# A change to a kernel

A Trainium2 kernel in raw Bass. Each change is traced through the code before it is run; then its result is given, and at the end why.

## The inputs

From the reference program:

~~~python
D_MODEL = 2048
BATCH = 1
SEQ = 256
DEPTH = 2
EPS = 1e-6
NEG = -1e30
QB = 128
MLA_HEADS = 8
MLA_Q_RANK = 384
MLA_KV_RANK = 128
MLA_NOPE = 64
MLA_ROPE = 32
MLA_V = 64
MLA_QK = MLA_NOPE + MLA_ROPE
ROPE_THETA = 10000.0
DIL_HEADS = 12
DIL_HD = 64
DIL_W = DIL_HEADS * DIL_HD
DIL_PATTERNS = ((128, 1), (512, 4), (2048, 16))
N_BUCKETS = 32
BUCKET_MAX_DIST = 1024
ML_HEADS = 4
ML_HD = 192
ML_W = ML_HEADS * ML_HD
ML_CONV = 5
ML_CHUNK = 128
ML_F_BIAS_LO = 3.0
ML_F_BIAS_HI = 6.0
N_GROUPS = 4
EXPERTS_PER_GROUP = 4
N_EXPERTS = N_GROUPS * EXPERTS_PER_GROUP
MOE_TOPK = 2
D_EXPERT = 512
IN_SIZES = (MLA_Q_RANK, MLA_KV_RANK, MLA_ROPE, DIL_W, DIL_W, DIL_W, ML_W, ML_W, ML_W, 4 * ML_HEADS)
C_IN = sum(IN_SIZES)
D_MIX = MLA_HEADS * MLA_V + DIL_W + ML_W
kernel_name = 'hybrid_mla_dilated_mlstm_hmoe_encoder'
~~~

The reference program's inputs, by name, type and shape:

~~~text
x: float32 [1, 256, 2048]
positions: int32 [1, 256]
rel_bias: float32 [32, 12]
norm_mix: float32 [2, 2048]
w_in: float32 [2, 2048, 5168]
mla_norm_cq: float32 [2, 384]
mla_w_uq: float32 [2, 384, 768]
mla_norm_ckv: float32 [2, 128]
mla_w_ukv: float32 [2, 128, 1024]
mla_q_norm: float32 [2, 96]
mla_k_norm: float32 [2, 96]
dil_q_norm: float32 [2, 64]
dil_k_norm: float32 [2, 64]
ml_conv_w: float32 [2, 5, 768]
ml_conv_b: float32 [2, 768]
ml_w_q: float32 [2, 4, 192, 192]
ml_w_k: float32 [2, 4, 192, 192]
ml_gate_bias: float32 [2, 2, 2, 4]
ml_out_norm: float32 [2, 768]
w_out: float32 [2, 2048, 2048]
norm_ffn: float32 [2, 2048]
router_group_w: float32 [2, 2048, 4]
router_group_b: float32 [2, 4]
router_expert_w: float32 [2, 2048, 16]
router_expert_b: float32 [2, 16]
moe_w_gate: float32 [2, 16, 2048, 512]
moe_w_up: float32 [2, 16, 2048, 512]
moe_w_down: float32 [2, 16, 512, 2048]
~~~

## The kernel

This version passes the check below. Parts that the changes do not touch are left out, as marked.

~~~python
from contextlib import ExitStack
import numpy as np
import concourse.bass as bass
from concourse import mybir
F32 = mybir.dt.float32
I32 = mybir.dt.int32
ALU = mybir.AluOpType
ACT = mybir.ActivationFunctionType
AX = mybir.AxisListType.X
P = 128
S = 256
NT = S // P
D = 2048
KT = D // P
DEPTH = 2
# ... lines 16 to 25 left out
H_M, HD_M, TAPS = 4, 192, 5
# ... lines 27 to 31 left out
NE = NG * EPG
CAP = 64
NE_PAD = NE + 2
CAP_T = CAP // NT
# ... lines 36 to 50 left out
CH = 256
# ... lines 52 to 76 left out
H_TOP = HD_M - P
# ... lines 78 to 83 left out
K_ID, K_FLIP, K_MASK = 0, P, 2 * P
# ... lines 85 to 114 left out
class Uses:
    def __init__(self, n):
        self.n, self.at = n, {}
        self.count = {"pre": [0] * n, "layer": [0] * n}
        self.part = "pre"
    def once(self, name, r):
        c = self.count[self.part]
        self.at[name] = (self.part, r, c[r])
        c[r] += 1
    def where(self, name):
        return self.at[name][1]
    def before(self, name, l=0):
        part, r, k = self.at[name]
# ... lines 128 to 134 stand in the diff
N_BPAIR = N_OUT // 2
TOKENS_EARLY, TOKENS_LATE = (0, 1), (4, 5, 2, 6, 3, 7)
K_B = KT - K_A
HB = K_B // 2
HALF_B = HB * CH
N_APAIR = N_OUT // 2
# ... lines 141 to 146 stand in the diff
    homes = [{(k, p): p * KT + k for k in range(KT) for p in range(2)}]
    for q in range(1, N_QUAD):
        left = [[homes[-1][k, p] for k in range(KT)] for p in range(2)]
# ... lines 150 to 152 left out
def plan_banks():
# ... lines 154 to 167 left out
    for d in range(2):
        b.once(f"rows{d}", 6 + d)
# ... lines 170 to 207 left out
    for j, bank in zip(TOKENS_EARLY + TOKENS_LATE, (2, 3, 4, 2, 3, 4, 0, 1)):
# ... lines 209 to 212 left out
        b.once(f"gx{n}_0", 4 + n % 4)
    for i in range(NE // 2):
        b.once(f"g0_{i}", 0)
# ... lines 216 to 221 stand in the diff
                b.once(f"gx{n}_{quad}", 4 + n % 4)
        b.once(f"u1_{i}", 3)
# ... lines 224 to 234 stand in the diff
    b.once(f"dy4_{NE // 2 - 1}", 4)
    for k in range(KT // 2):
        b.once(f"sc{k}_{NE // 2 - 1}", LAST_BANKS[k])
# ... lines 238 to 243 left out
    if at in MLA_AT:
# ... lines 245 to 317 left out
def build(nc, a, consts, onehot, lncount, out):
    with ExitStack() as ctx:
# ... lines 320 to 324 left out
        X = sb("X", [P, KT, S])
# ... lines 326 to 328 left out
        K = sb("K", [P, N_CONST])
# ... lines 330 to 356 left out
        ps = ctx.enter_context(nc.psum_tensor("ps", [P, 8, 512], F32))
# ... lines 358 to 363 left out
        ident, flip = K[:, K_ID:K_ID + P], K[:, K_FLIP:K_FLIP + P]
# ... lines 365 to 371 left out
        xtok = prf[:, 0:NT * D].rearrange("p (t d) -> p t d", t=NT)
        at = KT * S
        tri = prf[:, at:at + P]
        Sw = prf[0:2 * CAP, at + 704:at + 704 + S]
# ... lines 376 to 379 left out
        Y = probf[0:2 * CAP, 0:D]
# ... lines 381 to 436 left out
        def parts_of(h):
            lo, hi = h * HD_M, (h + 1) * HD_M
# ... lines 439 to 451 left out
        halves_in = {f"{n}{j}": sem(f"halves_in_{n}{j}") for n in ("g0", "u0", "g1", "u1", "dn0", "dn1") for j in range(2)}
# ... lines 453 to 462 left out
        def after(name, l, j=0, i=None, stride=0):
# ... lines 464 to 475 left out
        def bank(name):
            return ps[:, BANKS.where(name), :]
        def ready(name, l=0):
            return psum_full[BANKS.where(name)], BANKS.before(name, l) + 1
        def freed(name, l=0):
            return psum_free[BANKS.where(name)], BANKS.before(name, l)
        def copied(name, l=0):
            return psum_free[BANKS.where(name)], BANKS.before(name, l) + 1
        def made(name):
            return psum_full[BANKS.where(name)], 1
        def read(name):
            return psum_free[BANKS.where(name)], 1
# ... lines 488 to 538 left out
        def _(sp):
            sp.dma_start(par[:, :, :], a["params"]).then_inc(par_in, 16)
            def load_x(q):
                sp.dma_start(X[:, 4 * q:4 * q + 4, :], a["x_t"][:, 4 * q:4 * q + 4, :]).then_inc(x_in[q], 16)
            def load(name, l, src, width=SLOT):
                due = empty(name, l)
                if due:
                    sp.wait_ge(*due)
                sp.dma_start(slot(name)[:, 0:width], src).then_inc(slot_full[SLOTS.where(name)], 16)
            def load_gate(j, l):
                load(f"g0{j}_0", l, a["moe_w_gate"][l, j, 0])
            for l in range(DEPTH):
                due, part = empty("c0", l), KT // 4 * LAT[0][1]
                if due:
                    sp.wait_ge(*due)
                for q in range(4):
                    if l == 0:
                        load_x(q)
                    sp.dma_start(slot("c0")[:, q * part:(q + 1) * part], a["w_lat0"][l][:, q * part:(q + 1) * part]).then_inc(
                        c0_in[q] if q < 3 else slot_full[SLOTS.where("c0")], 16)
                if l:
                    sp.wait_ge(*ready(f"sc0_{NE // 2 - 1}", l - 1))
# ... lines 561 to 570 left out
                for j in range(N_OUT):
                    if j == 5:
                        sp.wait_ge(*copied(f"do{H_D // 2 - 1}", l))
                        sp.dma_start(w_rt.rearrange("p k c -> p (k c)"), a["w_router"][l]).then_inc(rw_in, 16)
# ... lines 575 to 583 left out
                def load_piece(reader, q):
# ... lines 585 to 587 left out
                    sp.wait_ge(*(ready(f"{reader}_0", l) if last else after(f"{reader}_piece", l, q)))
                    for name, src in source.items():
                        if IN_PIECES[name] == reader:
                            sp.dma_start(slot(name)[:, q * n:(q + 1) * n], src[:, q * n:(q + 1) * n]).then_inc(
                                slot_full[SLOTS.where(name)] if last else pieces_in[name], 16)
                def load_halves(n, w):
                    for lo, hi in ((0, 2), (2, 3), (3, 4)) if n in ("u1", "dn1") else ((0, 2), (2, 4)):
                        for j in range(2):
                            name = f"{n}{j}_{NE // 2 - 1}"
                            if lo == 0:
                                sp.wait_ge(*empty(name, l))
                            part = slice(lo * (SLOT // 4), hi * (SLOT // 4))
                            sp.dma_start(slot(name)[:, part], w[j][:, part]).then_inc(
                                halves_in[f"{n}{j}"] if lo == 0 else slot_full[SLOTS.where(name)] if hi == 4 else third_in[f"{n}{j}"], 16)
                for i in range(NE // 2 - 1):
# ... lines 603 to 611 left out
                    if i == 0:
                        load(EARLY, l, gate[l, 1, 1])
                        for q in range(4):
                            load_piece("g0", q)
                            load_piece("u0", q)
# ... lines 617 to 620 left out
                for n, w, half in (("g0", gate, 0), ("u0", up, 0), ("g1", gate, 1), ("u1", up, 1), ("dn0", down, 0), ("dn1", down, 1)):
# ... lines 622 to 624 left out
                wait_alone(sp, *after("flags", l))
                runs, due = sweep_due(sp)
                with sp.If(due > 0):
                    with sp.Fori(0, NE) as e:
                        sp.wait_ge(sweep_dve, runs * SWEEP_DVE + 4 + e * 2)
                        for n, (w, half) in enumerate(SWEEP_BLOCKS):
# ... lines 631 to 637 stand in the diff
        def _(pool):
            pool.wait_ge(x_in[3], 16)
            pool.dma_start(K[:, :], consts).then_inc(const_in, 16)
# ... lines 641 to 652 left out
            for l in range(DEPTH):
                if l:
                    for k in range(KT // 2):
                        pool.wait_ge(*copied(f"sc{k}_{NE // 2 - 1}", l - 1))
                    pool.dma_start(x_dram, X[:, :, :]).then_inc(x_out, 16)
# ... lines 658 to 676 left out
                pool.dma_start(X[:, :, :], x_dram if l else a["x_t"]).then_inc(x_back, 16)
# ... lines 678 to 680 left out
            pool.wait_ge(x_back, 16 * DEPTH)
            pool.wait_ge(bias_out, 32 + 16 * (DEPTH - 1))
        @block.tensor
        def _(pe):
            def mm(o, lhsT, rhs, start=True, stop=True):
                return pe.matmul(o, lhsT, rhs, start=start, stop=stop, skip_group_check=True)
# ... lines 687 to 691 left out
            def project(name, l, w, t):
                if t == 0:
                    pe.wait_ge(*freed(name, l))
# ... lines 695 to 697 left out
                if t == NT - 1:
                    last.then_inc(*made(name))
            def attention(kind, pairs, s, l):
                if s >= 3:
                    u = s - 3
                    name = f"{kind}o{u}"
                    pe.wait_ge(*freed(name, l))
# ... lines 705 to 711 left out
                    last.then_inc(*made(name))
                if 1 <= s <= pairs:
                    u = s - 1
                    for j in range(2):
                        pe.wait_ge(*freed(f"{kind}s{2 * u + j}", l))
                        pe.wait_ge(*copied(f"{kind}t{u}{j if kind == 'a' else 0}", l))
                    for t in range(NT):
                        for j in range(2):
                            qk = qkT[0:QK_A, u % 2, j, :] if kind == "a" else qkT[j * HD_D:(j + 1) * HD_D, u % 2, 0, :]
                            last = mm(bank(f"{kind}s{2 * u + j}")[:, t * S:(t + 1) * S], qk[:, t * P:(t + 1) * P], qk[:, S:2 * S])
                            if t == NT - 1:
                                last.then_inc(*made(f"{kind}s{2 * u + j}"))
                if 2 <= s <= pairs + 1:
                    u = s - 2
                    for j in range(2):
                        h = 2 * u + j
                        name = f"{kind}p{h}"
                        pe.wait_ge(*freed(name, l))
# ... lines 730 to 734 left out
                        last.then_inc(*made(name))
                if s < pairs and kind == "d":
                    pe.wait_ge(*freed(f"dt{s}0", l))
# ... lines 738 to 741 left out
                    last.then_inc(*made(f"dt{s}0"))
                if s < pairs and kind == "a":
                    for j in range(2):
                        name, h = f"at{s}{j}", 2 * s + j
                        pe.wait_ge(*freed(name, l))
# ... lines 747 to 750 left out
                        last.then_inc(*made(name))
            def project_u(m, l):
# ... lines 753 to 755 left out
                pe.wait_ge(*freed(name, l))
# ... lines 757 to 759 left out
                last.then_inc(*made(name))
            def queries_keys(g, l):
# ... lines 762 to 764 left out
                for i in "ab":
                    pe.wait_ge(*freed(f"mq{i}{g}", l))
# ... lines 767 to 769 left out
                for n in range(2):
# ... lines 771 to 775 left out
                    if n == 0:
                        pe.wait_ge(*freed(f"mqc{g}", l))
                    mm(o[1][top, :], w_qk[:, n, a, P:HD_M], uc[:, a, :], True, False)
                    mm(o[1][low, :], w_qk[:, n, c, 0:H_TOP], uc[:, c, :], True, False)
                    if n == 1:
                        last_a.then_inc(*made(f"mqa{g}"))
                        last_b.then_inc(*made(f"mqb{g}"))
                    mm(o[1][top, :], w_qk[top, n, b, P:HD_M], uc[top, b, :], False, True)
                    last = mm(o[1][low, :], w_qk[low, n, b, 0:H_TOP], uc[low, b, :], False, True)
                last.then_inc(*made(f"mqc{g}"))
            def scores(g, l):
                for c in "abc":
                    pe.wait_ge(*copied(f"mq{c}{g}", l))
                for j in range(2):
                    pe.wait_ge(*freed(f"ms{2 * g + j}", l))
                for s in range(NT):
# ... lines 792 to 794 left out
                    for j in range(2):
                        rows = slice(j * H_TOP, (j + 1) * H_TOP)
                        last = mm(o[j], mqk[rows, 1, 1, s * P:(s + 1) * P], mqk[rows, 0, 1, :], False, True)
                        if s == NT - 1:
                            last.then_inc(*made(f"ms{2 * g + j}"))
            def values(g, l):
                pe.wait_ge(*copied(f"ms{g}", l))
                for d in range(2):
                    name = f"n{g}{d}"
                    pe.wait_ge(*freed(name, l))
# ... lines 805 to 810 left out
                    last.then_inc(*made(name))
            def mixed(l):
                pe.wait_ge(*after("y_ml", l))
                for j in range(5, KT // 2):
                    name = f"y{j}"
                    pe.wait_ge(*freed(name, l))
# ... lines 817 to 821 left out
                    last.then_inc(*made(name))
            def product_a(name, u, l):
# ... lines 824 to 837 left out
                pe.wait_ge(*freed(name, l))
# ... lines 839 to 843 left out
                last.then_inc(*made(name))
            def product_out(name, u, l):
# ... lines 846 to 861 left out
                pe.wait_ge(*freed(name, l))
# ... lines 863 to 866 left out
                last.then_inc(*made(name))
            for l in range(DEPTH):
                pe.wait_ge(*freed("c0", l))
# ... lines 870 to 876 left out
                last.then_inc(*made("c0"))
                for j, n in ((1, LAT[1][1]), (2, LAT[2][1])):
                    pe.wait_ge(*loaded(f"c{j}", l))
                    for t in range(NT):
                        project(f"c{j}", l, slot(f"c{j}")[:, 0:KT * n].rearrange("p (k c) -> p k c", k=KT), t)
                        if j == 1 and t == 1:
                            pe.wait_ge(*freed("ssq", l))
# ... lines 884 to 887 left out
                            last.then_inc(*made("ssq"))
                if l == 0:
                    pe.wait_ge(bias_in, 48)
                    mm(bank("bias")[0:H_D, :], rb, oh).then_inc(*made("bias"))
# ... lines 892 to 895 left out
                for t in range(NT):
                    pe.wait_ge(*freed(f"lat{t}", l))
                    for k in range(4):
                        last = pe.transpose(bank(f"lat{t}")[:, k * P:(k + 1) * P], PR[:, t, k * P:(k + 1) * P], ident)
                    last.then_inc(*made(f"lat{t}"))
# ... lines 901 to 903 left out
                for t in range(NT):
                    for j in range(4):
                        name = f"up{t}{j}"
                        pe.wait_ge(*freed(name, l))
# ... lines 908 to 914 left out
                        last.then_inc(*made(name))
# ... lines 916 to 918 left out
                for d in range(2):
                    pe.wait_ge(*freed(f"rows{d}", l))
# ... lines 921 to 924 left out
                    last.then_inc(*made(f"rows{d}"))
# ... lines 926 to 929 left out
                def product(name, u):
# ... lines 931 to 944 left out
                    pe.wait_ge(*freed(name, l))
                    for k in range(HK):
                        last = mm(bank(name)[:, half * CH:(half + 1) * CH], lhs[:, k, :], rhs[:, k, :], first and k == 0, k == HK - 1)
                    last.then_inc(*made(name))
                def step(at):
                    if at == 3:
                        pe.wait_ge(*freed("gcols", l))
# ... lines 952 to 957 left out
                        last.then_inc(*made("gcols"))
# ... lines 959 to 1003 left out
                def by_token(j):
                    t, g = j // (KT // 4), j % (KT // 4)
                    pe.wait_ge(*freed(f"xt{j}", l))
                    for q in range(4):
                        last = pe.transpose(bank(f"xt{j}")[:, q * P:(q + 1) * P], X[:, 4 * g + q, t * P:(t + 1) * P], ident)
                    last.then_inc(*made(f"xt{j}"))
                def route(j):
                    pe.wait_ge(*copied(f"b{('c21', 'c12')[j % 2]}_{j // 2}", l))
                    if j == 0:
                        pe.wait_ge(*after("w_rg", l))
                        pe.wait_ge(*freed("route", l))
# ... lines 1015 to 1018 left out
                    if j == N_OUT - 1:
                        last.then_inc(*made("route"))
# ... lines 1021 to 1032 left out
                pe.wait_ge(*freed("ss2", l))
# ... lines 1034 to 1040 left out
                last.then_inc(*made("ss2"))
                pe.wait_ge(*freed("lg", l))
# ... lines 1043 to 1045 left out
                last.then_inc(*made("lg"))
# ... lines 1047 to 1050 left out
                for name, w in (("rank", tri), ("count", ones[:, :])):
                    pe.wait_ge(*freed(name, l))
                    for t in range(NT):
                        last = mm(bank(name)[:, t * NE:(t + 1) * NE], w, picked[:, t, 0:NE])
                    last.then_inc(*made(name))
                by_token(TOKENS_LATE[-1])
                def gather(quad, ns):
                    for n in ns:
                        name = f"gx{n}_{quad}"
                        pe.wait_ge(*freed(name, l))
# ... lines 1061 to 1068 left out
                        last.then_inc(*made(name))
# ... lines 1070 to 1076 left out
                def expert(n, i, quarters=range(4)):
                    name = f"{n}_{i}"
                    w = [slot(f"{n}{j}_{i}").rearrange("p (k c) -> p k c", k=KT) for j in range(2)]
                    if 0 in quarters:
                        for j in range(2):
                            block_in(f"{n}{j}_{i}")
                        pe.wait_ge(*freed(name, l))
                    for q in quarters:
                        if i == NE // 2 - 1 and q == 2 and n == "u1":
                            for j in range(2):
                                pe.wait_ge(third_in[f"{n}{j}"], 16 * (l + 1))
                        elif i == NE // 2 - 1 and q == (3 if n == "u1" else 2):
                            for j in range(2):
                                pe.wait_ge(*loaded(f"{n}{j}_{i}", l))
                        for k in range(4 * q, 4 * q + 4):
                            if n == "g0" and i % 2 == 0 and k % 2 == 0:
                                pe.wait_ge(*copied(f"gx{k // 2}_{i // 2}", l))
                            for j in range(2):
                                own_rows = slice(j * CAP, (j + 1) * CAP)
                                last = mm(bank(name)[own_rows, 0:CH], xg(k, i)[:, own_rows], w[j][:, k, :], k == 0, k == KT - 1)
                        if q == 3:
                            last.then_inc(*made(name))
                        elif i == 0 and (q + 1) % (4 // PIECES[n]) == 0:
                            last.then_inc(*signal(f"{n}_piece"))
                def turn_h(half, i):
                    name = f"ht{half}_{i}"
                    pe.wait_ge(*copied(f"u{half}_{i}", l))
                    pe.wait_ge(*freed(name, l))
                    for q in range(2):
                        last = pe.transpose(bank(name)[:, q * 2 * CAP:(q + 1) * 2 * CAP], gated[:, (2 * half + q) * P:(2 * half + q + 1) * P], ident)
# ... lines 1107 to 1122 stand in the diff
                    for t in range(NT):
                        last = pe.transpose(bank(f"sw_{i}")[0:2 * CAP, t * P:(t + 1) * P], Gw[:, t, :], ident)
                    last.then_inc(*made(f"sw_{i}"))
                def written(i):
                    pe.wait_ge(*copied(f"sw_{i}", l))
                    for n in range(4):
                        pe.wait_ge(*copied(f"dy{n}_{i}", l))
                gather(0, (0, 1, 2))
                for q in range(4):
                    expert("g0", 0, (q,))
                    expert("u0", 0, (q,))
                    gather(0, range(2 * q + 3, min(2 * q + 5, PARTS)))
                for i in range(NE // 2):
# ... lines 1136 to 1159 stand in the diff
                        gather(gathered_in(i), range(PARTS // 2))
# ... lines 1161 to 1175 stand in the diff
                    def down(name, half, lo, hi):
                        w = [slot(f"dn{half}{j}_{i}").rearrange("p (n k c) -> p n k c", n=4, k=4) for j in range(2)]
                        pe.wait_ge(*freed(name, l))
                        for k in range(4):
                            if k == 2 and (half, lo) == (0, 0):
                                pe.wait_ge(*copied(f"ht1_{i}", l))
                            for j in range(2):
                                own_rows = slice(j * CAP, (j + 1) * CAP)
                                last = mm(bank(name)[own_rows, 0:(hi - lo) * CH], hs[:, k, own_rows], w[j][:, lo:hi, k, :], k == 0, k == 3)
                        last.then_inc(*made(name))
# ... lines 1186 to 1188 left out
                    if i == NE // 2 - 1:
# ... lines 1190 to 1196 left out
                        scatter(i, (0, 1))
# ... lines 1198 to 1217 left out
                with nc.body(f"sweep_{l}", valid_engines=[mybir.EngineType.PE]):
# ... lines 1219 to 1230 left out
                    for k in range(KT):
                        for t in range(NT):
                            last = mm(ps[:, k // 2, k % 2 * S + t * P:k % 2 * S + (t + 1) * P], xtok[:, t, k * P:(k + 1) * P], diag[:, t, :])
                    last.then_inc(sweep_pe, 1)
                    wait_alone(pe, sweep_dve, runs * SWEEP_DVE + 4)
                    with pe.Fori(0, NE) as e:
                        pe.wait_ge(sweep_load, runs * (NE * 96) + 96 + e * 96)
                        pe.wait_ge(sweep_dve, runs * SWEEP_DVE + 4 + e * 2)
                        for n in range(4):
                            w = ring[:, n, :].rearrange("p (k c) -> p k c", k=KT)
                            for q in range(2):
                                for k in range(KT):
                                    last = mm(ps[:, n, q * S:(q + 1) * S], w[:, k, q * P:(q + 1) * P], XN[:, k, :], k == 0, k == KT - 1)
                        last.then_inc(sweep_pe, 1)
                        pe.wait_ge(sweep_dve, runs * SWEEP_DVE + 5 + e * 2)
                        for half in range(2):
                            w = ring[:, 4 + half, :].rearrange("p (n k c) -> p n k c", n=4, k=4)
                            for q in range(KT // 2):
                                o = ps[:, (4 + q // 2) if half == 0 else q // 2, q % 2 * S:(q % 2 + 1) * S]
                                for k in range(4):
                                    last = mm(o, w[:, q // 2, k, q % 2 * P:(q % 2 + 1) * P], hT[:, k, :], k == 0, k == 3)
                            last.then_inc(sweep_pe, 1)
                    wait_alone(pe, sweep_dve, runs * SWEEP_DVE + SWEEP_DVE)
                    pe.br(f"all_placed_{l}")
# ... lines 1255 to 1261 stand in the diff
            return par96[:, l, r:r + 1]
        def t_h(ap, h):
            return ap.rearrange("p t (h w) -> p t h w", h=h)
# ... lines 1265 to 1272 left out
        def cells(u):
# ... lines 1274 to 1278 left out
            edges = sorted({0, CH} | {lo for lo, _, _ in one + two})
            found = []
            for lo, hi in zip(edges, edges[1:]):
                at = [next(c + lo - first for first, c, n in part if first <= lo < first + n) for part in (one, two)]
                found.append((lo, hi - lo, at[0], at[1]))
# ... lines 1284 to 1291 left out
        def _(dve):
# ... lines 1293 to 1321 left out
            def gained(k, l):
                dve.tensor_scalar(XN[:, k, :], X[:, k, :], pcol(l, R_MIX + k), None, ALU.mult).then_inc(*signal("xg_even"))
# ... lines 1324 to 1339 left out
            def convolve(j, l):
                s = j - TAPS // 2
                lo, hi = max(0, -s), S - max(0, s)
# ... lines 1343 to 1400 left out
            for l in range(DEPTH):
# ... lines 1402 to 1539 left out
                def evict(name, u):
# ... lines 1541 to 1548 left out
                    for lo, n, ca, cb in cells(u):
                        to, plus = {"p6": ((0, cb), (1, ca)), "w": ((1, cb), (1, ca)), "p5": ((1, cb), (1, cb)),
# ... lines 1551 to 1856 left out
                def tokens_of_quad(quad):
                    for t in range(NT):
                        for j in range(QUAD):
                            ins = one_hot(Gm[:, t, j * CAP_T:(j + 1) * CAP_T], t, QUAD * quad + j, seen)
                        ins.then_inc(*signal("gm"))
                def add_moe(i, ks):
# ... lines 1863 to 1873 stand in the diff
                dve.tensor_reduce(rs1[:, 4, 0:1], bank("count")[:, 0:NT * NE], AX, ALU.max).then_inc(*read("count"))
                dve.wait_ge(*copied("count", l))
                do(dve.tensor_tensor(fl[:, 1:2], fl[:, 1:2], fl[:, 0:1], ALU.add))
                do(dve.tensor_scalar(fl[:, 0:1], rs1[:, 4, 0:1], float(CAP_T), None, ALU.is_gt))
# ... lines 1878 to 1897 left out
                def slots_kept(i):
                    dve.wait_ge(*ready(f"sw_{i}", l))
                    dve.tensor_copy(Sw, bank(f"sw_{i}")[0:2 * CAP, 0:S]).then_inc(*read(f"sw_{i}"))
# ... lines 1901 to 1903 left out
                own.wait()
                for i in range(NE // 2):
# ... lines 1906 to 1912 stand in the diff
                        dve.tensor_tensor(gated[:, half * CH:(half + 1) * CH], sgs[:, half * CH:(half + 1) * CH],
                                          bank(f"u{half}_{i}")[0:2 * CAP, 0:CH], ALU.mult).then_inc(*read(f"u{half}_{i}"))
                        if half == 0:
                            if i % 2 == 0 and i // 2 + 1 < N_QUAD:
# ... lines 1917 to 1941 stand in the diff
                    for t in range(NT):
                        ins = dve.tensor_scalar(diag[:, t, :], ident, rstd2[:, t:t + 1], None, ALU.mult)
# ... lines 1944 to 1954 left out
                    with dve.Fori(0, NE) as e:
# ... lines 1956 to 1963 left out
                        for k in range(KT // 2):
                            dve.wait_ge(sweep_pe, runs * SWEEP_PE + (5 + k // 4) + e * 3)
                            x = X[:, 2 * k:2 * k + 2, :].rearrange("p k s -> p (k s)")
                            ins = dve.tensor_tensor(x, x, ps[:, (4 + k) % 8, :], ALU.add)
                        ins.then_inc(sweep_dve, 1)
# ... lines 1969 to 1975 stand in the diff
        @block.scalar
        def _(act):
# ... lines 1978 to 1981 left out
            def gained(k, l):
                act.activation(XN[:, k, :], X[:, k, :], ACT.Copy, scale=pcol(l, R_MIX + k)).then_inc(*signal("xg_odd"))
            act.wait_ge(ones_set, 2)
            own.did(act.activation(scr[:, 2048:2049], ones[:, 0:1], ACT.Copy))
# ... lines 1986 to 1990 left out
            def keep(name, l, lo, w):
                act.wait_ge(*ready(name, l))
                for t in range(NT):
                    ins = act.activation(PR[:, t, lo:lo + w], bank(name)[:, t * CH:t * CH + w], ACT.Copy, scale=rstd_x[:, t:t + 1])
                ins.then_inc(*read(name))
            for l in range(DEPTH):
                def attention(kind, pairs, cols, s):
                    if s >= 3:
# ... lines 1999 to 2001 left out
                        if kind == "a":
                            act.activation(y_t(u), src, ACT.Copy).then_inc(*read(f"ao{u}"))
                        else:
                            act.activation(y_t(4 + u), src.rearrange("p (t n) -> p t n", t=NT), ACT.Copy).then_inc(*read(f"do{u}"))
# ... lines 2006 to 2032 left out
                for q in range(4):
                    act.activation(SQ[:, 4 * q:4 * q + 4, :].rearrange("p k s -> p (k s)"),
                                   X[:, 4 * q:4 * q + 4, :].rearrange("p k s -> p (k s)"), ACT.Square).then_inc(*signal("sq"))
# ... lines 2036 to 2053 left out
                for t in range(NT):
                    for j in range(2):
                        name = f"up{t}{j}"
                        act.wait_ge(*ready(name, l))
                        act.activation(q_mla[:, t, j * 384:(j + 1) * 384], bank(name)[:, 0:384], ACT.Copy).then_inc(*read(name))
# ... lines 2059 to 2068 left out
                for d in range(2):
                    act.wait_ge(*ready(f"rows{d}", l))
# ... lines 2071 to 2116 left out
                for j in range(2 * N_PAIR, N_SEQ):
                    for t in range(NT):
                        if t == NT - 1:
                            act.wait_ge(*ready(f"m{j}", l))
                            c = MO + (j - (N_SEQ - 3)) * CH
                            act.activation(PR[:, :, c:c + CH], bank(f"m{j}").rearrange("p (t c) -> p t c", t=NT), ACT.Copy).then_inc(*read(f"m{j}"))
# ... lines 2123 to 2128 left out
                def queries(g):
# ... lines 2130 to 2132 left out
                    for c, i in (("a", 0), ("c", 1)):
                        act.wait_ge(*ready(f"mq{c}{g}", l))
                        act.activation(mqk[:, 0, i, :], bank(f"mq{c}{g}")[:, 0:S], ACT.Copy)
                        act.activation(mqk[:, 1, i, :], bank(f"mq{c}{g}")[:, S:2 * S], ACT.Copy, scale=HD_M ** -0.5).then_inc(*read(f"mq{c}{g}"))
# ... lines 2137 to 2181 left out
                def by_token(j):
                    act.wait_ge(*ready(f"xt{j}", l))
                    act.activation(xtok[:, j // (KT // 4), j % (KT // 4) * 512:(j % (KT // 4) + 1) * 512], bank(f"xt{j}"), ACT.Copy).then_inc(*read(f"xt{j}"))
                for n in range(N_OUT):
# ... lines 2186 to 2189 left out
                    act.activation(sq_x[:, n % 2, :], X[:, 2 * j:2 * j + 2, :].rearrange("p k s -> p (k s)"), ACT.Square).then_inc(*signal("sq2"))
# ... lines 2191 to 2203 left out
                def gathered(quad, ns):
                    for n in ns:
                        name = f"gx{n}_{quad}"
                        act.wait_ge(*ready(name, l))
                        for q in range(2):
                            for p in range(2):
                                k = 2 * n + q
                                src = bank(name)[:, q * S:(q + 1) * S].rearrange("p (t a r) -> p t a r", t=NT, r=CAP_T)[:, :, 2 * p:2 * p + 2, :]
                                ins = act.activation(xg(k, 2 * quad + p).rearrange("p (j t r) -> p t j r", j=2, t=NT), src, ACT.Copy,
# ... lines 2213 to 2217 left out
                for i in range(NE // 2):
                    if i == NE // 2 - 1:
                        wait_alone(act, *after("flags", l))
                        runs, due = sweep_due(act)
                    for half in range(2):
                        act.wait_ge(*ready(f"g{half}_{i}", l))
# ... lines 2224 to 2232 stand in the diff
                        for half in range(2):
                            ins = act.activation(sg[:, half, :], ps[:, 2 * half, :], ACT.Silu)
                        ins.then_inc(sweep_act, 1)
# ... lines 2236 to 2242 stand in the diff
    lead, (rows, c) = w.shape[:-2], w.shape[-2:]
    w = w.reshape(*lead, rows // P, P, c // cols, cols)
    n = len(lead)
    w = w.transpose(*range(n), n + 2, n + 1, n, n + 3)
    return w.reshape(*lead, c // cols, P, rows // P * cols)
def laid_out(inputs):
# ... lines 2249 to 2252 left out
    mqk = np.concatenate([tiled(w[n].reshape(DEPTH, W_M, HD_M), HD_M)[:, 0] for n in ("ml_w_q", "ml_w_k")], axis=2)
    def by_chunk(rows):
        tiles = rows.reshape(DEPTH, -1, P, N_OUT, CH).transpose(0, 3, 1, 2, 4).reshape(DEPTH, -1, TILES, P, CH)
        return tiles.transpose(0, 1, 3, 2, 4).reshape(DEPTH, -1, P, SLOT)
    router = np.concatenate([w["router_group_w"], w["router_expert_w"], np.zeros((DEPTH, D, P // GROUPS - NG - NE), np.float32)], axis=2)
    def columns(*rows):
        return np.concatenate([r.reshape(DEPTH, -1, P) for r in rows], axis=1).transpose(2, 0, 1)
# ... lines 2260 to 2262 left out
    biases = np.concatenate([w["ml_gate_bias"].reshape(DEPTH, -1), w["router_group_b"], w["router_expert_b"]], axis=1)
    x_t = w["x"][0].T.reshape(KT, P, S).transpose(1, 0, 2)
    return {"w_lat0": tiled(early[:, :, :LAT[1][0]], LAT[0][1])[:, 0], "w_lat12": tiled(early[:, :, LAT[1][0]:], LAT[1][1]),
            "w_main": tiled(w_in[:, :, D_DQ:C_IN - 4 * H_M], CH), "w_up": up, "w_mqk": mqk,
            "w_out_a": w["w_out"][:, :K_A * P].reshape(DEPTH, K_A, P, N_OUT, CH)[:, list(A_ROWS)].transpose(0, 3, 2, 1, 4).reshape(DEPTH, N_OUT, P, 2 * HALF_A), "w_out_b": w["w_out"][:, K_A * P:].reshape(DEPTH, K_B, P, N_BPAIR, 2, CH).transpose(0, 3, 2, 4, 1, 5).reshape(DEPTH, N_BPAIR, P, 4 * HALF_B), "w_router": tiled(router, P // GROUPS)[:, 0], "params": params, "params96": params96, "biases": biases, "x_t": x_t,
# ... lines 2268 to 2283 left out
~~~

## The check

Each version is built for the chip and then run in the instruction-level simulator with its race detector on. The run must end, and the outputs must be finite and agree with the reference within bounds. A version can fail by a data race, a semaphore race, a deadlock, NaN or inf, wrong values, a read of memory that it has not written, or a refusal by the build. The simulator fills memory that was never written with NaN and refuses most reads of bytes that still belong to an earlier tile.

## Change 1, to the kernel above

~~~diff
--- before.py
+++ after.py
@@ -128,7 +128,6 @@
         if part == "pre":
             return k
         return self.count["pre"][r] + l * self.count["layer"][r] + k
-SCATTER_BANKS = (1, 2, 0, 1, 2, 0, 1, 2)
 LAST_BANKS = (1, 2, 3, 0, 1, 2, 3, 0)
 B_PRODUCTS = ("p1", "p6", "p5", "c11", "w", "c12", "c21")
 B_BANKS = ({"p1": 6, "c11": 6, "p6": 7, "w": 7, "c21": 7, "p5": 0, "c12": 0}, {"p1": 6, "c11": 6, "p6": 1, "w": 1, "c21": 1, "p5": 0, "c12": 0})
@@ -141,6 +140,10 @@
 HA = K_A // 2
 HALF_A = HA * CH
 A_ROWS = (0, 1, 4, 5, 6, 2, 3, 7, 8, 9)
+BY_HALF = tuple((slice((2 * t + j) * CAP_T, (2 * t + j + 1) * CAP_T), slice((2 * j + t) * CAP_T, (2 * j + t + 1) * CAP_T))
+                for t in range(NT) for j in range(2))
+def remade_in(k):
+    return 3 if k < KT // 4 else 4
 def gathered_in(i):
     return (i + 1) // 2 if i % 2 and i + 1 < NE // 2 else None
 def plan_homes():
@@ -216,6 +219,9 @@
         b.once(f"u0_{i}", 1)
         b.once(f"g1_{i}", 2)
         b.once(f"ht0_{i}", 0)
+        if i >= 1:
+            for k in range(KT // 2):
+                b.once(f"sc{k}_{i - 1}", 4 + k % 4)
         quad = gathered_in(i)
         if quad:
             for n in range(PARTS // 2):
@@ -224,11 +230,7 @@
         if quad:
             for n in range(PARTS // 2, PARTS):
                 b.once(f"gx{n}_{quad}", 4 + n % 4)
-        for k in range(KT // 2):
-            if k == KT // 4:
-                b.once(f"ht1_{i}", 3)
-            if i >= 1:
-                b.once(f"sc{k}_{i - 1}", SCATTER_BANKS[k] if i < NE // 2 - 1 else 4 + k % 4)
+        b.once(f"ht1_{i}", 3)
         b.once(f"sw_{i}", 0)
         for n in range(4):
             b.once(f"dy{n}_{i}", 4 + n)
@@ -631,7 +633,8 @@
                             sp.dma_start(ring[:, n, :], half_of(w, e, half)).then_inc(sweep_load, 16)
                     wait_alone(sp, sweep_dve, runs * SWEEP_DVE + SWEEP_DVE)
             for k in range(KT // 2):
-                sp.wait_ge(*copied(f"sc{k}_{NE // 2 - 1}", DEPTH - 1))
+                for t in range(NT):
+                    sp.wait_ge(*copied(f"sc{k // 2 * 2 + t}_{NE // 2 - 1}", DEPTH - 1))
                 sp.dma_start(out[:, 2 * k:2 * k + 2, :], X[:, 2 * k:2 * k + 2, :]).then_inc(done, 16)
             sp.wait_ge(done, 16 * KT // 2)
         @block.gpsimd
@@ -1107,16 +1110,19 @@
                     last.then_inc(*made(name))
                 def scatter(i, ks):
                     for k in ks:
-                        name = f"sc{k}_{i}"
-                        pe.wait_ge(*freed(name, l))
-                        if i == 0:
-                            for q in range(2):
-                                for t in range(NT):
-                                    c = q * S + t * P
-                                    mm(bank(name)[:, c:c + P], xtok[:, t, (2 * k + q) * P:(2 * k + q + 1) * P], ident, q == 0 and t == 0, False)
-                        for q in range(2):
-                            last = mm(bank(name)[:, q * S:(q + 1) * S], Y[:, (2 * k + q) * P:(2 * k + q + 1) * P], Sw, i > 0, True)
-                        last.then_inc(*made(name))
+                        pe.wait_ge(*freed(f"sc{k}_{i}", l))
+                    m = ks[0] // 2
+                    remade = i == remade_in(ks[0])
+                    for k in ks if remade else ():
+                        for b in range(4):
+                            mm(bank(f"sc{k}_{i}")[:, b * P:(b + 1) * P], xtok[:, k % 2, (4 * m + b) * P:(4 * m + b + 1) * P], ident, b == 0, False)
+                    for b in range(4):
+                        for k in ks:
+                            t = k % 2
+                            rows = slice(t * CAP, (t + 1) * CAP)
+                            last = mm(bank(f"sc{k}_{i}")[:, b * P:(b + 1) * P], Y[rows, (4 * m + b) * P:(4 * m + b + 1) * P], Sw[rows, t * P:(t + 1) * P], not remade, True)
+                            if b == 3:
+                                last.then_inc(*made(f"sc{k}_{i}"))
                 def slots_turned(i):
                     pe.wait_ge(*freed(f"sw_{i}", l))
                     pe.wait_ge(*after("gw", l, i))
@@ -1136,24 +1142,22 @@
                     if i == NE // 2 - 1:
                         wait_alone(pe, *after("flags", l))
                         runs, due = sweep_due(pe)
-                    if i == NE // 2 - 1:
+                    if i:
                         expert("g0", i, (0, 1))
                         written(i - 1)
                         scatter(i - 1, (0, 1))
                         expert("g0", i, (2, 3))
+                        scatter(i - 1, (2, 3))
                         expert("u0", i, (0, 1))
-                        scatter(i - 1, (2, 3))
+                        scatter(i - 1, (4, 5))
                         expert("u0", i, (2, 3))
+                        scatter(i - 1, (6, 7))
+                    if i == NE // 2 - 1:
                         expert("g1", i, (0, 1))
                         turn_h(0, i)
-                        scatter(i - 1, (4, 5))
                         expert("g1", i, (2, 3))
-                        scatter(i - 1, (6, 7))
                         slots_turned(i)
                     else:
-                        if i:
-                            expert("g0", i)
-                            expert("u0", i)
                         expert("g1", i)
                         turn_h(0, i)
                     if gathered_in(i):
@@ -1161,15 +1165,7 @@
                     expert("u1", i)
                     if gathered_in(i):
                         gather(gathered_in(i), range(PARTS // 2, PARTS))
-                    if i == 0:
-                        turn_h(1, 0)
-                    elif i == NE // 2 - 1:
-                        turn_h(1, i)
-                    else:
-                        written(i - 1)
-                        scatter(i - 1, range(KT // 4))
-                        turn_h(1, i)
-                        scatter(i - 1, range(KT // 4, KT // 2))
+                    turn_h(1, i)
                     if i < NE // 2 - 1:
                         slots_turned(i)
                     pe.wait_ge(*copied(f"ht0_{i}", l))
@@ -1255,7 +1251,7 @@
                 nc.switch_bb(f"all_placed_{l}")
                 for n in (3, 4):
                     pe.wait_ge(*copied(f"dy{n}_{NE // 2 - 1}", l))
-                    scatter(NE // 2 - 1, (n + 3,))
+                scatter(NE // 2 - 1, (6, 7))
         def pcol(l, r):
             return par[:, l, r:r + 1]
         def pcol96(l, r):
@@ -1863,11 +1859,12 @@
                     for k in ks:
                         name = f"sc{k}_{i}"
                         dve.wait_ge(*ready(name, l))
-                        x = X[:, 2 * k:2 * k + 2, :].rearrange("p k s -> p (k s)")
+                        x = X[:, k // 2 * 4:k // 2 * 4 + 4, k % 2 * P:(k % 2 + 1) * P]
+                        y = bank(name).rearrange("p (b s) -> p b s", b=4)
                         if i == 0:
-                            dve.tensor_copy(x, bank(name)).then_inc(*read(name))
+                            dve.tensor_copy(x, y).then_inc(*read(name))
                         else:
-                            dve.tensor_tensor(x, x, bank(name), ALU.add).then_inc(*read(name))
+                            dve.tensor_tensor(x, x, y, ALU.add).then_inc(*read(name))
                 own.wait()
                 tokens_of_quad(0)
                 dve.wait_ge(*ready("count", l))
@@ -1906,7 +1903,8 @@
                     if i == NE // 2 - 1:
                         dve.wait_ge(*after("flags", l))
                         runs, due = sweep_due(dve)
-                        add_moe(i - 1, range(KT // 4))
+                    if i:
+                        add_moe(i - 1, range(KT // 2))
                     for half in range(2):
                         dve.wait_ge(*copied(f"g{half}_{i}", l))
                         dve.wait_ge(*ready(f"u{half}_{i}", l))
@@ -1917,25 +1915,22 @@
                                 tokens_of_quad(i // 2 + 1)
                             for t in range(NT):
                                 for j in range(2):
-                                    c = j * CAP + t * CAP_T
+                                    c = t * CAP + j * CAP_T
                                     ins = one_hot(Gw[:, t, c:c + CAP_T], t, 2 * i + j, comb)
                             ins.then_inc(*signal("gw"))
-                        elif 1 <= i < NE // 2 - 1:
-                            add_moe(i - 1, range(KT // 4))
                         dve.wait_ge(*ready(f"ht{half}_{i}", l))
                         dve.tensor_copy(hs[:, 2 * half:2 * half + 2, :].rearrange("p k n -> p (k n)"), bank(f"ht{half}_{i}")[:, 0:4 * CAP]).then_inc(*read(f"ht{half}_{i}"))
                         if half == 0 and i == NE // 2 - 1:
-                            add_moe(i - 1, range(KT // 4, KT // 2))
                             slots_kept(i)
                     if i < NE // 2 - 1:
-                        if i >= 1:
-                            add_moe(i - 1, range(KT // 4, KT // 2))
                         slots_kept(i)
                     last = i == NE // 2 - 1
-                    for n, lo, w in ((1, 512, 512), (3, 1536, CH), (4, 1536 + CH, CH)) if last else ((1, 512, 512), (3, 1536, 512)):
+                    for n, lo, w in ((1, 512, 512), (4, 1536 + CH, CH)) if last else ((1, 512, 512), (3, 1536, 512)):
                         dve.wait_ge(*ready(f"dy{n}_{i}", l))
-                        dve.tensor_copy(Y[:, lo:lo + w], bank(f"dy{n}_{i}")[0:2 * CAP, 0:w]).then_inc(*read(f"dy{n}_{i}"))
-                        if last and n != 3:
+                        for to, at in BY_HALF:
+                            ins = dve.tensor_copy(Y[to, lo:lo + w], bank(f"dy{n}_{i}")[at, 0:w])
+                        ins.then_inc(*read(f"dy{n}_{i}"))
+                        if last:
                             add_moe(i, {1: (0, 1, 2, 3), 4: (4, 5)}[n])
                 with dve.If(due > 0):
                     dve.scalar_tensor_tensor(comb2, rank[:, :, 0:NE], CAP_T - 0.5, comb[:, :, 0:NE], ALU.is_gt, ALU.mult).then_inc(sweep_dve, 1)
@@ -1969,7 +1964,8 @@
                     wait_alone(dve, sweep_dve, runs * SWEEP_DVE + SWEEP_DVE)
                 for k in range(KT // 2):
                     if l + 1 < DEPTH:
-                        dve.wait_ge(*copied(f"sc{k}_{NE // 2 - 1}", l))
+                        for t in range(NT):
+                            dve.wait_ge(*copied(f"sc{k // 2 * 2 + t}_{NE // 2 - 1}", l))
                         gained(2 * k, l + 1)
                     if k in (2, 4):
                         add_moe(NE // 2 - 1, (5 + k // 2,))
@@ -2224,9 +2220,11 @@
                         act.activation(sgs[:, half * CH:(half + 1) * CH], bank(f"g{half}_{i}")[0:2 * CAP, 0:CH], ACT.Silu).then_inc(*read(f"g{half}_{i}"))
                     if gathered_in(i):
                         gathered(gathered_in(i), range(PARTS))
-                    for n in (0, 2):
+                    for n, w in ((0, 512), (2, 512), (3, CH)) if i == NE // 2 - 1 else ((0, 512), (2, 512)):
                         act.wait_ge(*ready(f"dy{n}_{i}", l))
-                        act.activation(Y[:, n * 512:(n + 1) * 512], bank(f"dy{n}_{i}")[0:2 * CAP, :], ACT.Copy).then_inc(*read(f"dy{n}_{i}"))
+                        for to, at in BY_HALF:
+                            ins = act.activation(Y[to, n * 512:n * 512 + w], bank(f"dy{n}_{i}")[at, 0:w], ACT.Copy)
+                        ins.then_inc(*read(f"dy{n}_{i}"))
                 with act.If(due > 0):
                     with act.Fori(0, NE) as e:
                         act.wait_ge(sweep_pe, runs * SWEEP_PE + 4 + e * 3)
@@ -2236,7 +2234,8 @@
                     wait_alone(act, sweep_dve, runs * SWEEP_DVE + SWEEP_DVE)
                 if l + 1 < DEPTH:
                     for k in range(KT // 2):
-                        act.wait_ge(*copied(f"sc{k}_{NE // 2 - 1}", l))
+                        for t in range(NT):
+                            act.wait_ge(*copied(f"sc{k // 2 * 2 + t}_{NE // 2 - 1}", l))
                         gained(2 * k + 1, l + 1)
 INPUTS = ["positions", "rel_bias"]
 def tiled(w, cols):
~~~

### Trace

1. The hunks, in order.
 - `SCATTER_BANKS` goes.
 - `BY_HALF` and `remade_in` appear.
 - `plan_banks` puts `sc{k}_{i-1}` on banks 4 to 7 after `ht0_i`, and `ht1_i` alone on bank 3.
 - SP output waits on two `sc` names.
 - `scatter` works on 64-row halves of `Y`/`Sw`, with pair `ks`.
 - The PE loop moves all scatters of i-1 between `g0` and `g1`.
 - The final scatter is `(6, 7)` together.
 - `add_moe` uses a 4-block, half-token view of `X`, and all of i-1 comes at the top of iteration i.
 - `Gw` columns become `t * CAP + j * CAP_T`.
 - `Y` copies are split by 32 rows on DVE and ACT, and the last `dy3` moves to ACT.
 - DVE and ACT `gained` wait on two names.

2. Bank plan against PE order. Per iteration the plan gives bank 0: g0, ht0, sw; bank 1: u0; bank 2: g1; bank 3: u1, ht1; banks 4-7: sc0-3, sc4-7, gx (odd i), dy.
 - PE in iteration 3 issues g0, sc(0,1), sc(2,3), u0, sc(4,5), sc(6,7), g1, ht0, gx 0-3, u1, gx 4-7, ht1, sw, dy.
 - Each bank sees the same sequence. In i=7, sw comes before u1, on bank 0 after ht0, so nothing swaps.
 - The last scatter keeps `LAST_BANKS` (1,2,3,0,1,2,3,0). Counts agree.

3. Does the earlier scatter deadlock? `sc4_{i-1}` on bank 4 needs `sc0_{i-1}` read.
 - DVE at the top of i runs `add_moe(i - 1, range(KT // 2))`, waiting only for `sc0..7`. Its previous work was the dy1 and dy3 copies, whose products PE had already issued.
 - PE `written(i - 1)` needs sw, dy0..3 copied: dy0 and dy2 by ACT, dy1 and dy3 by DVE, all in iteration i-1.
 - `g0_i` on bank 0 needs `sw_{i-1}` read, done by `slots_kept(i-1)`.
 - DVE reaches `u0_i` after sc7, and PE issues u0 quarters 2,3 before sc6,7. No cycle. At i=7 the flags wait precedes this as before.

4. Slot order. The gather layout is `"p (j t r)"`, so dy rows are j*64 + t*32. `BY_HALF`:
 - t=0,j=0: 0:32 from 0:32
 - t=0,j=1: 32:64 from 64:96
 - t=1,j=0: 64:96 from 32:64
 - t=1,j=1: 96:128 from 96:128
 
 `Y` row is t*64 + j*32, and `Gw` column is t*64 + j*32. They match. Starts at multiples of 32 with 32 rows stay inside one quadrant, and each copy has one PSUM input, so no pair of SBUF inputs differs in quadrant.

5. Scatter values. For k=5: m=2, t=1, `rows` = 64:128. Columns of `Y` are (8+b)*128, and `Sw[64:128, 128:256]` holds the slots of tile 1.
 - The dropped half was zero in the one-hot, since slots of tile 0 hold no tile 1 token.
 - Output [128, 128] lands at b*128. `add_moe` reads it as `(b s)` into `X[:, 8:12, 128:256]`. Shapes agree.

6. Is the residual added once? `xtok` products now come at i=3 for k<4 and i=4 for k>=4.
 - i=0 copies the bank over `X` with only the expert part. i=3 or 4 adds residual plus its own part.
 - `xtok` must live through PE iteration 5. The gather for quad 3 reads it in iteration 5, and the sweep reads it after iteration 7. Closed.
 - `X` is overwritten in iteration 1, after routing and the token transposes.

7. Accumulation flags. When remade, b=0 has start True per bank, and b=1..3 have start False onto cleared bits, so they overwrite. The later row-half product has start False and adds.
 - When not remade, every b has start True. That clears bits only, data stays, and no later matmul adds. The PSUM page of the Trainium skill says the same of `first_mm`.

8. Row tiles. K=64 at partition 0 and at 64 are different row tiles, and the Trainium skill's PSUM page warns that two of those in one bank collide.
 - Pairs use banks 4,5 then 6,7, finally 1,2 and 3,0. Even k always uses rows 0:64 and odd k rows 64:128, so each in-flight bank has one row tile.
 - sc4 reuses sc0's bank, with the same tile and a `freed` wait. The 128-row residual products span both row groups.

9. WAR on `Y` and `Sw`. `dy_i` copies wait `ready(dy)`, which PE makes after all scatters of i-1. The Trainium skill's TensorE page says matmuls start and complete in program order.
 - `slots_kept(i)` waits `ready(sw_i)`, also later than scatter(i-1), including i=7.

10. RAW on `X` within DVE. `sc0_2` on bank 4 waits for earlier reads of bank 4, including the increment of the `sc0_1` add, before DVE's `ready`. For i=7, bank 1 is not bank 4, but `dy0_7` on bank 4 waited for the `sc0_6` and `sc4_6` reads and precedes `sc0_7`. Ordered.

11. Last iteration. `dy3_7` is copied by ACT (w=256, columns 1536:1792) and dy4 by DVE (1792:2048). Disjoint.
 - PE waits copied dy3 and dy4 before scatter (6,7), whose columns are 1536:2048.
 - Scatter (0,1) reads columns 0:512, those of dy0, as before. The other calls of this iteration are left out; old and new pairs cover the same columns.
 - DVE copies dy1, adds 0..3, copies dy4, adds 4,5; nothing in it depends on dy3.

12. Does the sweep race with ACT on bank 7? PE's sweep writes `ps[:, k // 2]` up to bank 7. Formerly DVE had read dy3 before starting the sweep.
 - Now the order needs an ACT wait. PE's first sweep lines (1219 to 1230) are left out, so this stays open.
 - It matters only if more than 32 of 128 tokens pick one expert, where the mean is 16.

13. `Gw` initial bytes. Transposes read all 128 columns, while only t*64..t*64+64 are written. Old unwritten columns of t=0 were 32:64 and 96:128; new ones are 64:128. The clearing line is left out. A whole-tile clear serves both, and nothing printed shows a partial one.

14. After the loop. `gained(2k)` reads `X[:, 2k]`, in block k//2, from `sc{2*(k//2)}` and its neighbour.
 - DVE k=2 waits sc4-free names 2,3, then adds 6; k=4 waits 4,5, then adds 7; k=6 waits 6,7, already issued.
 - SP writes and ACT `gained` use the same pair. The Pool wait covers all eight.

15. Weighing. The riskiest new access is ACT's late read of `dy3_7`. For the final scatter it is closed by `pe.wait_ge(*copied(f"dy{n}_{NE // 2 - 1}", l))`; against a taken sweep the lines are unseen. The layout, bank order, flags and residual timing all close, so a pass is expected.

Verdict before the run: it passes the check (chance of passing: 80 in 100).

### Result

The version passed the check. It also gave the right result on a Trainium2 chip.

## Why change 1 passed

A near version failed with a data race:

~~~text
PsumBankConflict: PSUM bank conflict (core 0): PE WRITE(ps) and the earlier PE WRITE(ps) both use PSUM bank 4, partitions 0-31, and nothing orders them: the earlier instruction is PE instruction #1698 and engine PE is only synchronized with PE instructions through #1679. PSUM collision: two Tensor Engine matmuls from different row tiles (stationary operands at SBUF partitions 0 and 64, tiling mode 64x128) write the same PSUM bank quadrant (partitions 0-127 and 0-127) without ordering. The PE array runs different row tiles of one tiling mode concurrently; on trn2 this is NRT error 1004 (PSUM_COLLISION) at 4 or more fp32 columns per matmul and silently wrong sums at 1-2 columns.
[cut]
~~~

From that version to this one (the hunks that bear on the fault; 3 others are left out):

~~~diff
--- before.py
+++ after.py
@@ -1111,18 +1112,16 @@
                     for k in ks:
                         pe.wait_ge(*freed(f"sc{k}_{i}", l))
+                    m = ks[0] // 2
                     remade = i == remade_in(ks[0])
                     for k in ks if remade else ():
-                        for q in range(2):
-                            for t in range(NT):
-                                c = q * S + t * P
-                                mm(bank(f"sc{k}_{i}")[:, c:c + P], xtok[:, t, (2 * k + q) * P:(2 * k + q + 1) * P], ident, q == 0 and t == 0, False)
-                    for crossed in range(2):
-                        for q in range(2):
-                            for n, k in enumerate(ks):
-                                for t in ((n + crossed) % 2,) if len(ks) == 2 else (crossed,):
-                                    rows, c = slice(t * CAP, (t + 1) * CAP), q * S + t * P
-                                    last = mm(bank(f"sc{k}_{i}")[:, c:c + P], Y[rows, (2 * k + q) * P:(2 * k + q + 1) * P], Sw[rows, t * P:(t + 1) * P], not remade, True)
-                                    if crossed and q:
-                                        last.then_inc(*made(f"sc{k}_{i}"))
+                        for b in range(4):
+                            mm(bank(f"sc{k}_{i}")[:, b * P:(b + 1) * P], xtok[:, k % 2, (4 * m + b) * P:(4 * m + b + 1) * P], ident, b == 0, False)
+                    for b in range(4):
+                        for k in ks:
+                            t = k % 2
+                            rows = slice(t * CAP, (t + 1) * CAP)
+                            last = mm(bank(f"sc{k}_{i}")[:, b * P:(b + 1) * P], Y[rows, (4 * m + b) * P:(4 * m + b + 1) * P], Sw[rows, t * P:(t + 1) * P], not remade, True)
+                            if b == 3:
+                                last.then_inc(*made(f"sc{k}_{i}"))
                 def slots_turned(i):
                     pe.wait_ge(*freed(f"sw_{i}", l))
@@ -1253,5 +1252,5 @@
                 for n in (3, 4):
                     pe.wait_ge(*copied(f"dy{n}_{NE // 2 - 1}", l))
-                    scatter(NE // 2 - 1, (n + 3,))
+                scatter(NE // 2 - 1, (6, 7))
         def pcol(l, r):
             return par[:, l, r:r + 1]
@@ -1861,9 +1860,10 @@
                         name = f"sc{k}_{i}"
                         dve.wait_ge(*ready(name, l))
-                        x = X[:, 2 * k:2 * k + 2, :].rearrange("p k s -> p (k s)")
+                        x = X[:, k // 2 * 4:k // 2 * 4 + 4, k % 2 * P:(k % 2 + 1) * P]
+                        y = bank(name).rearrange("p (b s) -> p b s", b=4)
                         if i == 0:
-                            dve.tensor_copy(x, bank(name)).then_inc(*read(name))
+                            dve.tensor_copy(x, y).then_inc(*read(name))
                         else:
-                            dve.tensor_tensor(x, x, bank(name), ALU.add).then_inc(*read(name))
+                            dve.tensor_tensor(x, x, y, ALU.add).then_inc(*read(name))
                 own.wait()
                 tokens_of_quad(0)
~~~

The place most likely to break is the new half-height contraction in `scatter`. `rows = slice(t * CAP, (t + 1) * CAP)` with `CAP = 64` puts the stationary operand at partition 0 or 64, so two row tiles exist. The line that keeps this right is `t = k % 2`: all four `b` products of one `sc` bank use one row tile, and the two tiles of a pair go to different banks, such as 4 and 5.

The near version kept a bank per two feature blocks with all 256 tokens. Its `for crossed in range(2)` loop sent both values of `t` into `bank(f"sc{k}_{i}")`, in different columns but over all partitions. Its message names PE writes from partitions 0 and 64 in bank 4 with nothing ordering them. The likely pair is the `crossed` 0 and 1 products of one `sc` name on that bank; the message does not name it.

The deciding rule is in the message and in the Trainium skill's PSUM page: different row tiles must not write one bank and quadrant at once. Queue order alone does not prevent it.

The view `X[:, k // 2 * 4:k // 2 * 4 + 4, k % 2 * P:(k % 2 + 1) * P]` matches the new bank contents. When `sc4` reuses the bank of `sc0`, the tile is the same and `freed` makes PE wait for the DVE read.

The trace in hindsight. The forecast was right. Step 8 decided it: one row tile per bank, for the reason the near version's message later gives. Step 12 left open whether the overflow sweep could write bank 7 before ACT reads `dy3_7`; the passing runs settle it only if the sweep was taken, which nothing printed shows. Step 13 rested on a left-out clearing of `Gw`; the pass and the right chip result remove that doubt for the inputs used. Step 11 rested on left-out scatter calls of the last iteration, and the pass supports its reading.

To carry over. When a matmul's contraction is split into row tiles at different SBUF start partitions, list every product written to each PSUM bank and quadrant and check that two row tiles of one tiling mode never meet there without a wait or an explicit drain, even in disjoint columns.
